# A change to a kernel

A Trainium2 kernel in Tile. Each change is traced through the code before it is run; then its result is given, and at the end why.

## The inputs

From the reference program:

~~~python
D_MODEL = 1024
BATCH = 1
SEQ = 512
DEPTH = 2
CTX_LEN = 256
GRID_W = 64
N_EVEN = (DEPTH + 1) // 2
N_ODD = DEPTH // 2
EPS = 1e-6
NA_HEADS = 8
NA_DIM = 64
NA_WIN_R = 8
NA_WIN_C = 16
A_W = NA_HEADS * NA_DIM
DN_HEADS = 4
DN_DIM = 128
DN_W = DN_HEADS * DN_DIM
DN_CHUNK = 64
CONV_K = 3
ROPE_BASE = 10000.0
EVEN_IN = 3 * A_W + 4 * DN_W + 4 * DN_HEADS
GM_HALF = 3 * D_MODEL
GM_GROUPS = 8
GM_CHUNK = 128
D_FF = 4 * D_MODEL
kernel_name = 'hybrid_na_gdn_gmlp_diffusion_block'
_drawn_inputs = setup_inputs
def setup_inputs(seed: int = 0) -> dict:
    key = jax.random.key(seed)
    ks = jax.random.split(key, 24)
    f32 = jnp.float32
    D = D_MODEL
    def nrm(k, shape, s):
        return jax.random.normal(k, shape, f32) * s
    x = nrm(ks[0], (BATCH, SEQ, D), 1.0)
    c = nrm(ks[1], (BATCH, D), 1.0)
    ctx = nrm(ks[2], (BATCH, CTX_LEN, D), 1.0)
    c_ctx = nrm(ks[3], (D,), 1.0)
    w_ada = nrm(ks[4], (DEPTH, D, 6 * D), 0.5 * D ** -0.5)
    b_ada = nrm(ks[5], (DEPTH, 6 * D), 0.02)
    g_norm_mix = 1.0 + nrm(ks[6], (DEPTH, D), 0.02)
    g_norm_ffn = 1.0 + nrm(ks[7], (DEPTH, D), 0.02)
    w_in_even = nrm(ks[8], (N_EVEN, D, EVEN_IN), D ** -0.5)
    w_out_even = nrm(ks[9], (N_EVEN, A_W + DN_W, D), (A_W + DN_W) ** -0.5)
    na_rpb = nrm(ks[10], (N_EVEN, NA_HEADS, 2 * NA_WIN_R - 1, 2 * NA_WIN_C - 1), 0.1)
    dn_conv = nrm(ks[11], (N_EVEN, CONV_K, 3 * DN_W), CONV_K ** -0.5)
    dn_a_log = jnp.log(jax.random.uniform(ks[12], (N_EVEN, 2, DN_HEADS), f32, 1.0, 16.0))
    dt = jnp.exp(jax.random.uniform(ks[13], (N_EVEN, 2, DN_HEADS), f32, math.log(1e-3), math.log(1e-1)))
    dn_dt_bias = dt + jnp.log(-jnp.expm1(-dt))
    dn_g_out = 1.0 + nrm(ks[14], (N_EVEN, DN_DIM), 0.02)
    w_in_odd = nrm(ks[15], (N_ODD, D, 2 * GM_HALF), D ** -0.5)
    gm_g_v = 1.0 + nrm(ks[16], (N_ODD, GM_HALF), 0.02)
    gm_ws = nrm(ks[17], (N_ODD, GM_GROUPS, GM_CHUNK, GM_CHUNK), GM_CHUNK ** -0.5)
    gm_bs = 1.0 + nrm(ks[18], (N_ODD, GM_GROUPS, GM_CHUNK), 0.1)
    w_out_odd = nrm(ks[19], (N_ODD, GM_HALF, D), GM_HALF ** -0.5)
    w_ff1 = nrm(ks[20], (DEPTH, D, D_FF), D ** -0.5)
    w_ff2 = nrm(ks[21], (DEPTH, D_FF, D), D_FF ** -0.5)
    g_final = 1.0 + nrm(ks[22], (D,), 0.02)
    return {'x': x, 'c': c, 'ctx': ctx, 'c_ctx': c_ctx, 'w_ada': w_ada, 'b_ada': b_ada,
            'g_norm_mix': g_norm_mix, 'g_norm_ffn': g_norm_ffn, 'w_in_even': w_in_even,
            'w_out_even': w_out_even, 'na_rpb': na_rpb, 'dn_conv': dn_conv, 'dn_a_log': dn_a_log,
            'dn_dt_bias': dn_dt_bias, 'dn_g_out': dn_g_out, 'w_in_odd': w_in_odd, 'gm_g_v': gm_g_v,
            'gm_ws': gm_ws, 'gm_bs': gm_bs, 'w_out_odd': w_out_odd, 'w_ff1': w_ff1, 'w_ff2': w_ff2,
            'g_final': g_final}
def setup_inputs(seed=0):
    import zlib
    import numpy as np
    out = dict(_drawn_inputs(seed))
    spreads = {}
    factors = {'g_norm_mix': 6.904,
     'g_norm_ffn': 4.476,
     'na_rpb': 8.0,
     'dn_g_out': 8.0,
     'gm_g_v': 8.0,
     'gm_bs': 3.105,
     'g_final': 2.832}
    for name, (base, spread) in spreads.items():
        noise = np.random.default_rng([zlib.crc32(name.encode()), seed]).standard_normal(out[name].shape)
        drawn = base * np.exp(spread * noise) if base else spread * noise
        out[name] = __import__('jax').numpy.asarray(drawn.astype(out[name].dtype))
    for name, factor in factors.items():
        out[name] = (out[name] * factor).astype(out[name].dtype)
    return out
~~~

## The kernel

This version passes the check below. Parts that the changes do not touch are left out, as marked.

~~~python
from contextlib import ExitStack
import concourse.bass as bass
import concourse.tile as tile
from concourse import mybir
from concourse._compat import with_exitstack
F32 = mybir.dt.float32
F32R = mybir.dt.float32r
I32 = mybir.dt.int32
AF = mybir.ActivationFunctionType
ALU = mybir.AluOpType
AX = mybir.AxisListType
P = 128
T = 512
TC = 256
KD = 8
EPS = 1e-6
NEG = -1.0e30
NS = 3
FIRST, SECOND = range(0, 4), range(4, 8)
AHEAD = 2500
NSTEP = 8 * (16 * 256 + 16)
V_C, V_BADA, V_GMIX, V_GFFN, V_GFIN, V_CONV, V_GV, V_GO = 0, 16, 112, 128, 144, 152, 188, 212
V_N = 213
EVEN_TILES = [("ba", 0), ("dk", 0), ("dk", 1), ("dk", 2), ("dv", 0), ("ka", 0), ("dv", 1), ("dk", 3), ("dq", 0), ("dq", 1),
              ("va", 0), ("va", 1), ("ka", 1), ("qa", 0), ("qa", 1), ("dv", 2), ("dv", 3), ("dq", 2), ("dq", 3), ("qa", 2),
              ("va", 2), ("ka", 2), ("ka", 3), ("dg", 0), ("va", 3), ("dg", 1), ("dg", 2), ("qa", 3), ("dg", 3)]
EVEN_COL = {"ba": 3584, "qa": 0, "ka": 512, "va": 1024, "dq": 1536, "dk": 2048, "dv": 2560, "dg": 3072}
class Builder:
    def __init__(self, ctx, tc, d):
        self.tc, self.nc, self.d = tc, tc.nc, d
        mk = lambda **k: ctx.enter_context(tc.tile_pool(**k))
        self.const = mk(name="const", bufs=1)
        self.keep = mk(name="keep", bufs=1)
        self.raw = mk(name="raw", bufs=3)
        self.whi = mk(name="whi", bufs=3)
        self.wlo = mk(name="wlo", bufs=3)
        self.small = mk(name="small", bufs=6)
        self.dram = mk(name="dram", bufs=1, space=bass.MemoryType.DRAM)
        self.bg = []
        self.quiet = False
    def phase(self, ctx, sb, ps):
        tc = self.tc
        self.pool = ctx.enter_context(tc.tile_pool(name="ph", bufs=1, reuse_waits="tile"))
        self.ps = ctx.enter_context(tc.tile_pool(name="ps", bufs=1, space=bass.MemoryType.PSUM, reuse_waits="tile"))
        self.n_sb, self.n_ps = sb, ps
    KEEP = {"h": 24}
    def u(self, name, dt=F32, tag="t"):
        if tag in self.KEEP:
            return self.keep.tile([P, 512], dt, name=name, tag=tag, bufs=self.KEEP[tag])
        return self.pool.tile([P, 512], dt, name=name, tag=tag, bufs=self.n_sb[tag])
    def s(self, name, n=64):
        return self.small.tile([P, n], F32, name=name, tag=f"s{n}")
    def p(self, name, tag="pd"):
        return self.ps.tile([P, 512], F32, name=name, tag=tag, bufs=self.n_ps[tag])
    def stream_init(self):
        self.next_tile = 0
        self.split_engine = self.nc.gpsimd
        self.ready = []
        self.ahead = 0
    def _load(self, dma=None):
        w = self.raw.tile([P, 1024], F32, name="wraw", tag="w", bufs=2)
        self.load = (dma or self.nc.sync.dma_start)(out=w, in_=self.d["wall"][self.next_tile])
        self.next_tile += 1
        return w
    def _split(self, w, engine=None):
        hi = self.whi.tile([P, 1024], F32R, name="whi", tag="h")
        lo = self.wlo.tile([P, 1024], F32R, name="wlo", tag="l")
        self.nc.scalar.copy(out=hi, in_=w)
        (engine or self.split_engine).tensor_tensor(out=lo, in0=w, in1=hi.bitcast(F32), op=ALU.subtract)
        return hi, lo
    def _split_halves(self, w):
        out = []
        for o in (0, 512):
            hi, lo = self.u("whim", F32R, "m"), self.u("wlom", F32R, "m")
            self.nc.scalar.copy(out=hi, in_=w[:, o:o + 512])
            self.split_engine.tensor_tensor(out=lo, in0=w[:, o:o + 512], in1=hi.bitcast(F32), op=ALU.subtract)
            out += [hi, lo]
        return out
    def wtile(self, ticks=1, spare=False):
        while len(self.ready) < 2 and self.next_tile < self.d["wall"].shape[0]:
            with self.tc.high_priority(self.ahead):
                self.ready.append((self._split_halves if spare else self._split)(self._load()))
        if not self.quiet:
            for _ in range(ticks):
                self.tick()
        self.ahead = min(2 * self.ahead, AHEAD)
        return self.ready.pop(0)
    def tick(self):
        while self.bg:
            try:
                next(self.bg[0])
                return
            except StopIteration:
                self.bg.pop(0)
    def drain(self, job):
        while job in self.bg:
            self.tick()
    def mm3(self, out, wt, ks, h, c0=0, c1=T, first=True, last=True, k0=0):
        n = len(ks)
        for i, k in enumerate(ks):
            if len(wt) == 2:
                wh, wl = [t[:, (k0 + i) * P:(k0 + i + 1) * P] for t in wt]
            else:
                wh, wl = [t[:, (k0 + i) % 4 * P:((k0 + i) % 4 + 1) * P] for t in wt[(k0 + i) // 4 * 2:(k0 + i) // 4 * 2 + 2]]
            hh, hl = h(k, c0, c1)
            self.nc.tensor.matmul(out=out, lhsT=wh, rhs=hh, start=(first and i == 0), stop=False)
            self.nc.tensor.matmul(out=out, lhsT=wh, rhs=hl, start=False, stop=False)
            self.nc.tensor.matmul(out=out, lhsT=wl, rhs=hh, start=False, stop=(last and i == n - 1))
    def rsqrt_steps(self, y, v, n, cubic=False):
        nc = self.nc
# ... lines 111 to 113 left out
        yield nc.vector.tensor_scalar(out=y.bitcast(I32), in0=t.bitcast(I32), scalar1=-1.0,
                                      scalar2=float(0x5F3759DF), op0=ALU.mult, op1=ALU.add)
        for _ in range(1 if cubic else 3):
            yield nc.vector.tensor_tensor(out=t, in0=y, in1=y, op=ALU.mult)
            yield nc.vector.scalar_tensor_tensor(out=t, in0=t, scalar=-0.5, in1=v, op0=ALU.mult, op1=ALU.mult)
# ... lines 119 to 126 left out
    def rsqrt(self, v, n):
        y = self.s("rsy")[:, 0:n]
        for _ in self.rsqrt_steps(y, v, n, True):
            pass
        return y
    def mean_square(self, acc, c0, c1, n_feat, last=None):
        nc = self.nc
        n = (c1 - c0) // P
        st = self.p("st", "pt")
        parts = [acc] if last is None else [acc, last]
        for c in range(n):
            for i, t in enumerate(parts):
# ... lines 139 to 144 left out
    def rstd(self, acc, c0, c1, n_feat, last=None):
        return self.rsqrt(self.mean_square(acc, c0, c1, n_feat, last), (c1 - c0) // P)
    def bcast(self, r):
        nc = self.nc
        n = r.shape[-1]
        rb = self.p("rb", "pt")
        for c in range(n):
            nc.tensor.matmul(out=rb[:, c * P:(c + 1) * P], lhsT=r[:, c:c + 1].to_broadcast([P, P]), rhs=self.ident,
                             start=True, stop=True)
        return rb
    def sq_acc(self, x, acc, c0, c1, first, tag="t", engine=None):
        nc = self.nc
        if first:
            nc.scalar.activation(out=acc[:, c0:c1], in_=x[:, c0:c1], func=AF.Square)
        else:
            sq = self.u("sq", tag=tag)
            nc.scalar.activation(out=sq[:, c0:c1], in_=x[:, c0:c1], func=AF.Square)
            (engine or nc.vector).tensor_tensor(out=acc[:, c0:c1], in0=acc[:, c0:c1], in1=sq[:, c0:c1], op=ALU.add)
    def modulate(self, x, rb, gsc, sh, hi, lo):
        nc = self.nc
        n = x.shape[-1]
        t = self.u("modt")[:, 0:n]
        nc.vector.scalar_tensor_tensor(out=t, in0=x, scalar=gsc, in1=rb, op0=ALU.mult, op1=ALU.mult)
        nc.scalar.activation(out=hi, in_=t, func=AF.Identity, bias=sh)
        nc.vector.scalar_tensor_tensor(out=lo, in0=t, scalar=sh, in1=hi.bitcast(F32), op0=ALU.add,
                                       op1=ALU.subtract)
    def ada_job(self, l, i, out, sc_g=None):
        nc = self.nc
        acc = self.small.tile([P, 2, KD], F32, name="adaacc", tag="adaacc", bufs=2)
        for m in range(KD):
            w = self.raw.tile([P, 1024], F32, name="araw", tag="a")
            with self.tc.issue_after(self.load.ins):
                nc.sync.dma_start(out=w, in_=self.d["adat"][l, i * KD + m])
            for k in range(2):
                ks = slice(k * 512, (k + 1) * 512)
                nc.vector.tensor_tensor_reduce(out=w[:, ks], in0=w[:, ks], in1=self.silrow[:, ks], scale=1.0, scalar=0.0,
                                               op0=ALU.mult, op1=ALU.add, accum_out=acc[:, k, m:m + 1])
            if m < KD - 1:
# ... lines 183 to 189 left out
    def ada(self, l, i, name, g=None):
        out = self.const.tile([P, KD], F32, name=name)
        job = self.ada_job(l, i, out, g)
        self.bg.append(job)
        def get():
            self.drain(job)
            return out
        return get
    def gscale(self, sc, g, name):
        out = self.const.tile([P, KD], F32, name=name)
        self.nc.vector.scalar_tensor_tensor(out=out, in0=sc, scalar=1.0, in1=g, op0=ALU.add, op1=ALU.mult)
        return out
    def start(self):
        nc, d = self.nc, self.d
        self.stream_init()
        self.vec = self.const.tile([P, V_N], F32, name="vec")
        nc.scalar.dma_start(out=self.vec, in_=d["vec"])
        self.silrow = self.const.tile([P, 1024], F32, name="silrow")
        self.silrow_c = self.pool.tile([P, 1024], F32, name="silrow_c", tag="zb", bufs=2)
        self.ident = self.const.tile([P, P], F32, name="ident")
        nc.scalar.dma_start(out=self.ident, in_=d["cst"][:, 0:P])
        self.ones = self.const.tile([P, P], F32, name="ones")
# ... lines 212 to 214 left out
        xc = [self.pool.tile([P, 1024], F32, name=f"xc{i}", tag="kv", bufs=2) for i in range(2)]
        xc = [xc[i // 2][:, (i % 2) * 512:(i % 2 + 1) * 512] for i in range(4)]
        rows = ((self.silrow, d["c"][0:1024]), (self.silrow_c, d["c"][1024:2048]))
        for k in range(KD):
            nc.sync.dma_start(out=x[k], in_=d["x"][:, k])
            if k < 2:
                nc.sync.dma_start(out=rows[k][0][0:1], in_=rows[k][1].partition_broadcast(1))
        n0 = 3
        wsc, wsh, raws = [], [], []
        def load_scale(k):
            wsc.append([self.u("scraw", tag="g") for i in range(2)])
            for i in range(2):
                nc.sync.dma_start(out=wsc[k][i], in_=d["ada0"][k, i])
        def load_shift(k):
            if k % 2 == 0:
                t = self.raw.tile([P, 1024], F32, name="shraw", tag="a")
                nc.sync.dma_start(out=t, in_=d["adat"][0, k])
                wsh.append([t[:, 0:512], t[:, 512:1024]])
            else:
                wsh.append([self.u("shraw", tag="y") for i in range(2)])
                for i in range(2):
                    nc.sync.dma_start(out=wsh[k][i], in_=d["adat"][0, k, :, i * 512:(i + 1) * 512])
        load_scale(0)
        for k in range(KD):
            if k > 0:
                load_scale(k)
            if k < n0:
                raws.append(self._load())
            load_shift(k)
            if k == n0:
                for i in range(4):
                    nc.sync.dma_start(out=xc[i], in_=d["ctx"][:, i])
        w4 = self._load()
        pa, pr = self.p("pa", "pg"), self.p("pr", "pg")
        acc = self.u("acc", tag="c")
        rb_x, rb_c = self.u("rbx", tag="c"), self.u("rbc", tag="c")
        self.hh = [self.u(f"hh{k}", F32R, "h") for k in range(KD)]
        self.hl = [self.u(f"hl{k}", F32R, "h") for k in range(KD)]
        self.ch = [self.u(f"ch{k}", F32R, "h") for k in range(4)]
        self.cl = [self.u(f"cl{k}", F32R, "h") for k in range(4)]
        self.first = [(self.p("pl"), self.p("pc", "pg")) for m in range(n0)]
        mod = self.const.tile([P, KD, 2, 2], F32, name="mod0")
        b1 = self.const.tile([P, KD], F32, name="b1")
        nc.vector.tensor_scalar(out=b1, in0=self.vec[:, V_BADA + KD:V_BADA + 2 * KD], scalar1=1.0, scalar2=None, op0=ALU.add)
        sa = self.const.tile([P, KD, 2, 2], F32, name="sha0")
        junk = self.u("junk", tag="cos")
        scrows = self.u("scrows", tag="tri")
        def scale_products(k):
            if k >= KD:
                return
            row = pr[0:2, (k % 4) * P:(k % 4 + 1) * P]
            for r in range(KD):
                nc.tensor.matmul(out=row, lhsT=self.silc[:, 2 * r:2 * r + 2], rhs=wsc[k][r // 4][:, (r % 4) * P:(r % 4 + 1) * P],
                                 start=(r == 0), stop=(r == KD - 1))
            nc.scalar.copy(out=scrows[0:2, (k % 4) * P:(k % 4 + 1) * P], in_=row)
        def scale_columns(k):
            nc.tensor.transpose(out=pa[:, 2 * k:2 * k + 2], in_=scrows[0:2, (k % 4) * P:(k % 4 + 1) * P], identity=self.ident[0:2, 0:2])
        def shift_products(k):
            for c, i in ((0, 0), (0, 1), (1, 0), (1, 1)):
                row = (self.silrow, self.silrow_c)[c][:, i * 512:(i + 1) * 512]
                nc.vector.tensor_tensor_reduce(out=junk, in0=wsh[k][i], in1=row, scale=1.0, scalar=0.0,
                                               op0=ALU.mult, op1=ALU.add, accum_out=sa[:, k, i, c:c + 1])
        def modulation(k):
            nc.vector.scalar_tensor_tensor(out=mod[:, k, 0], in0=sa[:, k, 0], scalar=self.vec[:, V_BADA + k:V_BADA + k + 1],
                                           in1=sa[:, k, 1], op0=ALU.add, op1=ALU.add)
            nc.vector.tensor_scalar(out=mod[:, k, 1], in0=pa[:, 2 * k:2 * k + 2], scalar1=b1[:, k:k + 1],
                                    scalar2=self.vec[:, V_GMIX + k:V_GMIX + k + 1], op0=ALU.add, op1=ALU.mult)
        lat = [(x[k], rb_x, self.hh[k], self.hl[k]) for k in range(KD)]
        cut = lambda t, k: t[k // 2][:, (k % 2) * TC:(k % 2 + 1) * TC]
        cx = [(cut(xc, k), rb_c[:, 0:TC], cut(self.ch, k), cut(self.cl, k)) for k in range(KD)]
        def normalise(xk, rb, hi, lo):
            nc.gpsimd.tensor_tensor(out=xk, in0=xk, in1=rb, op=ALU.mult)
        def apply(k, c, xk, rb, hi, lo):
            t = dict(scale=mod[:, k, 1, c:c + 1], bias=mod[:, k, 0, c:c + 1])
            nc.scalar.activation(out=hi, in_=xk, func=AF.Identity, **t)
            if c == 0:
                nc.scalar.activation(out=xk, in_=xk, func=AF.Identity, **t)
            else:
                nc.vector.tensor_scalar(out=xk, in0=xk, scalar1=t["scale"], scalar2=t["bias"], op0=ALU.mult, op1=ALU.add)
        def low(xk, rb, hi, lo):
            (nc.gpsimd if lo.shape[-1] == T else nc.vector).tensor_tensor(out=lo, in0=xk, in1=hi.bitcast(F32), op=ALU.subtract)
        def project(m, k, c, h, n):
            if 0 <= k < KD:
                w = tuple(z[:, k * P:(k + 1) * P] for z in wts[m])
                self.mm3(self.first[m][c][:, 0:n], w, [k], h, 0, n, first=(k == 0), last=(k == KD - 1))
        sb = [self.p("sb", t) for t in ("pd", "pd", "pd", "pg")]
        halves = [row[:, i * 512:(i + 1) * 512] for row, _ in rows for i in range(2)]
        for ps, h in zip(sb, halves):
            nc.tensor.matmul(out=ps, lhsT=self.ones[0:1], rhs=h[0:1], start=True, stop=True)
        for k in range(KD):
            self.sq_acc(x[k], acc, 0, T, k == 0, tag="c")
        nc.scalar.activation(out=self.silc, in_=self.silc, func=AF.Silu)
        for i in range(3):
            nc.scalar.activation(out=halves[i], in_=sb[i], func=AF.Silu)
        r = self.rstd(acc, 0, T, 1024)
        wts = [self._split(raws[0], nc.gpsimd)]
        nc.scalar.activation(out=halves[3], in_=sb[3], func=AF.Silu)
        scale_products(0)
        rb = self.bcast(r)
        scale_columns(0)
        nc.scalar.copy(out=rb_x, in_=rb)
        shift_products(0)
        modulation(0)
        wts.append(self._split(raws[1], nc.vector))
        scale_products(1)
        scale_columns(1)
        normalise(*lat[0])
        normalise(*lat[1])
        apply(0, 0, *lat[0])
        low(*lat[0])
        shift_products(1)
        modulation(1)
        wts.append(self._split(raws[2], nc.vector))
        for k in range(KD):
            if k + 2 < KD:
                normalise(*lat[k + 2])
                scale_products(k + 2)
                shift_products(k + 2)
            project(0, k, 0, self.h_lat, T)
            if k + 2 < KD:
                scale_columns(k + 2)
                modulation(k + 2)
            if k + 1 < KD:
                apply(k + 1, 0, *lat[k + 1])
                low(*lat[k + 1])
            project(1, k, 0, self.h_lat, T)
            project(2, k - 1, 0, self.h_lat, T)
            if k == 3:
                sq = [self.u("sqc", tag="c") for i in range(4)]
                for i in range(4):
                    nc.scalar.activation(out=sq[i], in_=xc[i], func=AF.Square)
            if k == 5:
                for i, j in ((0, 1), (2, 3), (0, 2)):
                    nc.vector.tensor_tensor(out=sq[i], in0=sq[i], in1=sq[j], op=ALU.add)
                nc.vector.tensor_tensor(out=sq[0][:, 0:TC], in0=sq[0][:, 0:TC], in1=sq[0][:, TC:2 * TC], op=ALU.add)
                hi4 = self.raw.tile([P, 1024], F32R, name="whi4", tag="a")
                nc.scalar.copy(out=hi4, in_=w4)
            if k == 6:
                r = self.rstd(sq[0], 0, TC, 1024)
            if k == 7:
                nc.scalar.copy(out=rb_c[:, 0:TC], in_=self.bcast(r)[:, 0:TC])
                lo4 = self.raw.tile([P, 1024], F32R, name="wlo4", tag="a")
                nc.vector.tensor_tensor(out=lo4, in0=w4, in1=hi4.bitcast(F32), op=ALU.subtract)
                self.fourth = hi4, lo4
                for i in range(2):
                    normalise(*cx[i])
                    apply(i, 1, *cx[i])
                    low(*cx[i])
        project(2, KD - 1, 0, self.h_lat, T)
        for k in range(KD):
            if k + 2 < KD:
                normalise(*cx[k + 2])
                apply(k + 2, 1, *cx[k + 2])
                low(*cx[k + 2])
            for m in range(n0):
                project(m, k, 1, self.h_ctx, TC)
        self.ahead = 200
    def h_lat(self, k, c0, c1):
        return self.hh[k][:, c0:c1], self.hl[k][:, c0:c1]
    def h_ctx(self, k, c0, c1):
        o = (k % 2) * TC
        return self.ch[k // 2][:, o + c0:o + c1], self.cl[k // 2][:, o + c0:o + c1]
    def weave(self, streams):
        hop = 0.2
        clock = dict.fromkeys("PADG", 0.0)
        self.events = {}
        self.queue = 0.0
# ... lines 382 to 407 left out
    def dma(self, out, in_):
        self.queue = self.t = max(self.queue, self.t)
        self.queue += 0.45
        return self.nc.sync.dma_start(out=out, in_=in_)
    def signal(self, key, value=True, after=0.0):
        self.events[key] = value, self.t + after
        self.news = True
    def wait(self, key):
        while key not in self.events:
            yield None
        value, t = self.events[key]
        if t > self.t:
            yield "", t - self.t
        return value
    def take(self, tag):
        while not self.tokens[tag]:
            yield None
        t = self.tokens[tag].pop(0)
        if t > self.t:
            yield "", t - self.t
    def give(self, tag, after=0.0):
        self.tokens[tag] = sorted(self.tokens[tag] + [self.t + after])
        self.news = True
    def tu(self, name, tag, dt=F32):
        yield from self.take(tag)
        return self.u(name, dt, tag)
    def tp(self, name, tag):
        yield from self.take(tag)
        return self.p(name, tag)
    def weights(self):
        n0 = self.next_tile
        self.signal(("w", n0 - 1), self.fourth)
        for i in range(n0, len(EVEN_TILES) + 6):
            yield from self.take("w")
# ... lines 442 to 444 left out
            hi = self.whi.tile([P, 1024], F32R, name="whi", tag="h")
            lo = self.wlo.tile([P, 1024], F32R, name="wlo", tag="l")
            self.nc.scalar.copy(out=hi, in_=w)
            yield "A", 1.05
            self.nc.gpsimd.tensor_tensor(out=lo, in0=w, in1=hi.bitcast(F32), op=ALU.subtract)
            yield "G", 2.5
            self.give("w")
            if i < len(EVEN_TILES) + 4:
                self.signal(("w", i), (hi, lo))
            else:
                self.ready.append((hi, lo))
    def dense(self):
        for (kind, j), (pl, pc) in zip(EVEN_TILES, self.first):
            self.signal((kind, j), pl)
            self.signal((kind, j, "c"), pc)
        for i in range(len(self.first), len(EVEN_TILES)):
# ... lines 461 to 467 left out
            if kind in ("dk", "dv", "ka", "va"):
                pc = yield from self.tp("pc", "pd")
                for k in range(0, KD, 2):
                    for kk in (k, k + 1):
                        self.mm3(pc[:, 0:TC], wt, [kk], self.h_ctx, 0, TC, first=(kk == 0), last=(kk == KD - 1), k0=kk)
                    yield "P", 0.7
                self.signal((kind, j, "c"), pc)
            for tag in ("a", "a") if i == 3 else ("whi",):
                self.give(tag)
    def conv(self, key, n, tile_i, name, ptag="pd"):
# ... lines 478 to 480 left out
        w = self.vec[:, V_CONV + 3 * tile_i:V_CONV + 3 * tile_i + 3]
        nc.scalar.activation(out=out[:, 0:n], in_=ps[:, 0:n], func=AF.Copy, scale=w[:, 1:2])
        yield "A", 0.16 + n / 1150
        nc.vector.scalar_tensor_tensor(out=out[:, 1:n], in0=ps[:, 0:n - 1], scalar=w[:, 0:1], in1=out[:, 1:n],
# ... lines 485 to 489 left out
        self.give(ptag)
        nc.scalar.activation(out=out[:, 0:n], in_=out[:, 0:n], func=AF.Silu)
        yield "A", 0.16 + n / 1150
        return out
    def to_tokens(self, y, n, name, tag="pt"):
        tp = yield from self.tp(name, tag)
        for c in range(n // P):
            self.nc.tensor.transpose(out=tp[:, c * P:(c + 1) * P], in_=y[:, c * P:(c + 1) * P],
                                     identity=self.ident)
        yield "P", n / 1190
        return tp
    def sumsq_heads(self, tp, n, ss):
        sq = yield from self.tu("sqh", "sc")
        self.nc.scalar.activation(out=sq[:, 0:n], in_=tp[:, 0:n], func=AF.Square)
        yield "A", 0.16 + n / 1150
        self.nc.vector.tensor_reduce(out=ss, in_=sq[:, 0:n].rearrange("p (c d) -> p c d", d=P), axis=AX.X, op=ALU.add)
        yield "D", 0.15 + n / 960
        self.give("sc")
    def rope(self, tp, name):
# ... lines 509 to 516 left out
        for s in range(2):
            nc.vector.tensor_tensor(out=xv[:, :, s], in0=tv[:, :, 1 - s], in1=sv[:, :, s], op=ALU.mult)
            yield "D", 0.43
        nc.gpsimd.tensor_tensor(out=out, in0=out, in1=xs, op=ALU.add)
        yield "G", 1.2
        self.give("sc")
        return out
    def scale_heads(self, x, r, n):
        self.nc.vector.tensor_tensor(out=x.rearrange("p (c d) -> p c d", d=P), in0=x.rearrange("p (c d) -> p c d", d=P),
                                     in1=r.unsqueeze(2).to_broadcast([P, n, P]), op=ALU.mult)
        yield "D", 0.15 + n * P / 960
    def spill(self, g, t, which, n0, step, heads):
        kv = self.kv[g]
        for i, o in heads:
            dst = bass.AP(kv.tensor, kv.offset + n0 * P * 512 + which * 256 + i * P, [[512, P], [P * 512, step], [1, P]])
            self.dma(out=dst, in_=t[:, o:o + step * P].rearrange("p (c d) -> p c d", d=P))
    def rsqrt_woven(self, v, n, name):
        y = self.small.tile([P, 16], F32, name=name, tag="rs", bufs=3)[:, 0:n]
        for _ in self.rsqrt_steps(y, v, n):
            yield "D", 0.15
        return y
    def dn_keys(self, g):
        nc = self.nc
        ss = self.small.tile([P, 16], F32, name="ssk", tag="ss", bufs=3)
        kl = []
        for i in range(2):
            y = yield from self.conv(("dk", 2 * g + i), T, 4 + 2 * g + i, "ycv")
            yc = yield from self.conv(("dk", 2 * g + i, "c"), TC, 4 + 2 * g + i, "ycc", "pg" if g == 0 else "pd")
            if i == 0:
                if g > 0:
# ... lines 547 to 550 left out
            yield from self.sumsq_heads(tp, T, ss[:, 4 * i:4 * i + 4])
            kl.append((yield from self.rope(tp, "ktok")))
            self.give("pt")
            tc_ = yield from self.to_tokens(yc, TC, "tkc")
            self.give("y")
            yield from self.sumsq_heads(tc_, TC, ss[:, 8 + 2 * i:10 + 2 * i])
            nc.scalar.copy(out=kc[:, i * TC:(i + 1) * TC], in_=tc_[:, 0:TC])
            yield "A", 0.38
            self.give("pt")
# ... lines 560 to 563 left out
        for x, rr, sp in ((kl[0], r[:, 0:4], (2, 4, ((0, 0),))), (kl[1], r[:, 4:8], (2, 4, ((1, 0),))),
                          (kc, r[:, 8:12], (0, 2, ((0, 0), (1, TC))))):
            yield from self.scale_heads(x, rr, 4)
            self.spill(g, x, 0, *sp)
# ... lines 568 to 574 left out
        def f(n, i):
            if n < 2:
                o = i * TC + n * P
                return kT[2][:, o:o + P]
            return kT[i][:, (n - 2) * P:(n - 1) * P]
# ... lines 580 to 605 left out
    def dn_queries(self, g):
        nc = self.nc
        ss = self.small.tile([P, 16], F32, name="ssq", tag="ss", bufs=3)
# ... lines 609 to 639 left out
        ad = self.dram.tile([4, P, 512], F32, name=f"ad{g}")
# ... lines 641 to 656 left out
    def dn_gates(self):
        nc, d = self.nc, self.d
        mk = lambda name: self.const.tile([P, 48], F32, name=name)
        par = self.const.tile([P, 16], F32, name="dnpar")
# ... lines 661 to 665 left out
        nc.scalar.copy(out=bl[0:16], in_=pl[0:16])
        yield "A", 0.6
        self.give("pd")
        nc.scalar.copy(out=bc_[0:16, 0:TC], in_=pc[0:16, 0:TC])
# ... lines 670 to 724 left out
        nc.scalar.copy(out=self.gam, in_=pg[:, 0:48])
# ... lines 726 to 729 left out
        gs = self.small.tile([P, P], F32, name="gamT", tag="gamT", bufs=1)
        nc.scalar.copy(out=gs[0:48], in_=gt[0:48, 0:P])
        yield "A", 0.2
        self.give("pt")
        self.gd = self.dram.tile([48, P], F32, name="gd")
# ... lines 735 to 747 left out
    def gcol(n, dd, h):
        return dd * 24 + n * 4 + h
    def dn_matrices(self, g):
        nc = self.nc
        ndt = self.dram.tile([12 * NSTEP], F32, name=f"nd{g}")
        nd = lambda t, dd: bass.AP(ndt.tensor, ndt.offset + t * NSTEP + dd * P, [[256, P], [6 * NSTEP, 2], [1, P]])
        ed = self.dram.tile([2, 2, P, 512], F32, name=f"ed{g}")
        up, lo = self.tri[:, 2 * P:3 * P], self.tri[:, 3 * P:4 * P]
        sl = lambda t, n, i: t[:, ((n % 2) * 2 + i) * P:((n % 2) * 2 + i + 1) * P]
        yield from self.wait("gd")
        for m in range(3):
            E = []
# ... lines 760 to 801 left out
    def dn_base(self, g):
# ... lines 803 to 806 left out
        mk = lambda n: self.raw.tile([P, 1024], F32, name=n, tag="a")
        zd = self.dram.tile([96, 1024], F32, name=f"zd{g}")
# ... lines 809 to 812 left out
        n0 = nd(0, 0)
# ... lines 814 to 825 left out
        nc.scalar.copy(out=nb[bw], in_=raw[bw].rearrange("p s a b -> p s b a"))
# ... lines 827 to 857 left out
        zb = self.pool.tile([P, 1536], F32, name="zb", tag="zb", bufs=2)
# ... lines 859 to 898 left out
    ORDER = ((0, 1, 2, 3, 4, 5), (1, 0, 5, 4, 3, 2))
    def dn_inverses(self, g):
        nc = self.nc
        nd = yield from self.wait(("nd", g))
        def load(t):
            yield from self.take("nr")
            N = self.nm[t % 2]
            d4 = lambda dd: nd(t, dd)
            for b in range(0, P, 64):
                f, e = slice(b, b + 32), slice(b + 32, b + 64)
                self.dma(out=N[f, 0, :, e], in_=d4(0)[f, :, e])
                self.dma(out=N[e, 0, :, f], in_=d4(1)[e, :, f])
            f, e = slice(0, 64), slice(64, P)
            self.dma(out=N[f, 1, :, e], in_=d4(0)[f, :, e])
            self.dma(out=N[e, 1, :, f], in_=d4(1)[e, :, f])
            return N
# ... lines 915 to 919 left out
        N = yield from load(0)
        for t in range(6):
# ... lines 922 to 927 left out
            W = yield from self.tu("W", "g")
# ... lines 929 to 976 left out
            N = nxt
        self.give("zb")
        self.signal(("inverses", g))
    def dn_scan(self, g):
# ... lines 981 to 987 left out
        def load(t):
            yield from self.take("kv")
            kvt = self.pool.tile([P, 2, 2, 256], F32, name="kvt", tag="kv", bufs=2)
            for dd in range(2):
                self.dma(out=kvt[:, dd], in_=self.kv[g][order[dd][t]].rearrange("p (a f) -> p a f", a=2))
            return kvt
        def load_a(t):
            if not 2 <= t <= 5:
                return None
            ads = []
            for dd in range(2):
                ads.append((yield from self.wait(("ad", g, order[dd][t]))))
            yield from self.take("ar")
            A = self.u("Ar", tag="ar")
            for dd in range(2):
                ds = slice(dd * 256, (dd + 1) * 256)
                self.dma(out=A[:, ds], in_=ads[dd][:, ds])
            return A
        S = None
        nxt = yield from load(0)
        for t in range(6):
# ... lines 1009 to 1021 left out
            A = yield from load_a(t)
# ... lines 1023 to 1033 left out
            Z = yield from self.wait(("Z", g, t))
# ... lines 1035 to 1047 left out
            if t < 5:
# ... lines 1049 to 1052 left out
                S = yield from self.tu("S", "g")
# ... lines 1054 to 1188 left out
    def att_gates(self):
        self.gd_ = self.dram.tile([4, P, 512], F32, name="gated")
        for j in range(4):
            pl = yield from self.wait(("dg", j))
            gt = yield from self.tu("gateT", "y")
            self.nc.scalar.activation(out=gt, in_=pl, func=AF.Silu)
            yield "A", 0.6
            self.give("pd")
            self.dma(out=self.gd_[j], in_=gt)
            self.give("y", 2.0)
            self.signal(("gated", j), True, 2.5)
    def att_heads(self):
# ... lines 1201 to 1205 left out
        for h in range(8):
# ... lines 1207 to 1228 left out
            bm = self.pool.tile([P, 768], F32, name="bm", tag="bm", bufs=2)
# ... lines 1230 to 1239 left out
    def attention(self, lane, lanes):
        nc = self.nc
        for u in range(lane, 32, lanes):
            h, b = divmod(u, 4)
            j, po = h // 2, 64 * (h % 2)
            (vt, cx), O, (kh, kl, kc, qq), bm = yield from self.wait(("head", h))
            S = yield from self.tp("S", "pd")
            q = qq[:, b * P:(b + 1) * P]
            def score(o, *parts):
                for i, k in enumerate(parts):
                    nc.tensor.matmul(out=S[:, o:o + k.shape[-1]], lhsT=q, rhs=k, start=(i == 0), stop=(i == 1))
# ... lines 1251 to 1260 left out
            sm = self.small.tile([P, 8], F32, name="sm", tag="sm", bufs=6)
# ... lines 1262 to 1272 left out
            PT = yield from self.tu("PT", "c")
# ... lines 1274 to 1287 left out
    def att_finish(self):
        nc = self.nc
        for j in range(4):
# ... lines 1291 to 1298 left out
            O = self.events["head", 2 * j][0][1]
# ... lines 1300 to 1313 left out
    def dn_finish(self, g):
        nc = self.nc
        yield from self.wait(("o", g, 5))
        ss = self.small.tile([P, 16], F32, name="sso", tag="ss", bufs=3)
# ... lines 1318 to 1357 left out
    def ada_woven(self):
# ... lines 1359 to 1363 left out
        def load():
            if todo:
                i, m = todo.pop(0)
                yield from self.take("a")
                w = self.raw.tile([P, 1024], F32, name="araw", tag="a")
                self.dma(out=w, in_=self.d["adat"][0, i * KD + m])
                held.append((w, self.t + 3.5))
        yield from load()
        yield from load()
        for i, out, g in jobs:
            acc = self.small.tile([P, 2, KD], F32, name="adaacc", tag="adaacc", bufs=2)
# ... lines 1375 to 1392 left out
    def release_h(self):
        yield from self.wait(("va", 3, "c"))
        yield from self.wait(("dv", 3, "c"))
        for _ in range(8):
            self.give("h")
        for kind in ("dq", "dg", "qa"):
            yield from self.wait((kind, 3))
        for _ in range(16):
            self.give("h")
    def wait_output(self, ks):
        for key in ([("att", j) for j in range(4)] if ks[0] == 0 else [("finish", g) for g in range(2)]):
            yield from self.wait(key)
    def load_residual(self):
        yield from self.wait(("att", 2) if FIRST[0] == 0 else ("finish", 0))
        x = []
        for k in range(KD):
            if k % 4 == 0:
                if k == 4:
                    yield from self.wait(("att", 3) if FIRST[0] == 0 else ("finish", 0))
                while len(self.tokens["h"]) < 4:
                    yield None
# ... lines 1414 to 1421 left out
    def h_out(self, k, c0=0, c1=T):
        return self.ah[k][:, c0:c1], self.al[k][:, c0:c1]
# ... lines 1424 to 1442 left out
    def even_mixer(self):
# ... lines 1444 to 1446 left out
        self.beside16, self.beside32 = [self.const.tile([P, P], F32, name=f"beside{n}") for n in (16, 32)]
        self.row16 = self.const.tile([P, 2], F32, name="row16")
        self.n16 = self.const.tile([P, 12, P], F32, name="n16")
        self.zz = [self.const.tile([P, 2, 2, P], F32, name=f"zz{i}") for i in range(2)]
        self.nm = [self.pool.tile([P, 2, 2, P], F32, name=f"nm{i}", tag=f"nm{i}", bufs=1) for i in range(2)]
# ... lines 1452 to 1460 left out
        self.kv = [self.dram.tile([6, P, 512], F32, name=f"kvd{g}") for g in range(2)]
        self.kd_, self.vd = [self.dram.tile([4, P, n], F32, name=m) for n, m in ((1536, "kad"), (768, "vad"))]
        self.qd = self.dram.tile([4, 2, P, 512], F32, name="qad")
# ... lines 1464 to 1467 left out
        self.gt1, self.sh2, self.gsc2 = [self.const.tile([P, KD], F32, name=n) for n in ("gt1", "sh2", "gsc2")]
        L = 4
# ... lines 1470 to 1476 left out
    def even_out(self, then):
        def weights(m):
            if m % 2 == 0:
                self.wt = self.wtile(0)
            return [([w[:, (m % 2) * 512:(m % 2 + 1) * 512] for w in self.wt], SECOND)]
        self.begin_stats()
        self.residual_out(weights, self.h_out, self.gt1, KD, 4, then)
    def begin_stats(self):
        self.acc = self.u("accx")
    def add_residual(self, ps, m, gate, c0, c1, stats):
        self.nc.vector.scalar_tensor_tensor(out=self.x[m][:, c0:c1], in0=ps, scalar=gate[:, m:m + 1],
                                            in1=self.x[m][:, c0:c1], op0=ALU.mult, op1=ALU.add)
        if stats and m == KD - 1:
            self.last = self.u("sq", tag="d")
            self.nc.scalar.activation(out=self.last[:, c0:c1], in_=self.x[m][:, c0:c1], func=AF.Square)
        elif stats:
            self.sq_acc(self.x[m], self.acc, c0, c1, m == 0, "d")
    def residual_out(self, weights, h, gate, n_m, n_half, then=None):
        stats = then is not None
        def run(ps, parts, c0, c1):
            for i, (wt, ks) in enumerate(parts):
                self.mm3(ps, wt, ks, h, c0, c1, first=(i == 0), last=(i == len(parts) - 1))
# ... lines 1499 to 1502 left out
        rb = {}
# ... lines 1504 to 1516 left out
    def norm_in(self, gsc, sh):
        def half(rb, c0, c1):
            if c0 == 0:
                self.hh = [self.u(f"nh{k}", F32R, "h") for k in range(KD)]
                self.hl = [self.u(f"nl{k}", F32R, "h") for k in range(KD)]
            for k in range(KD):
                self.modulate(self.x[k][:, c0:c1], rb[:, 0:c1 - c0], gsc()[:, k:k + 1], sh()[:, k:k + 1],
                              self.hh[k][:, c0:c1], self.hl[k][:, c0:c1])
        return half
    def start_halves(self, n, done):
        held = []
        for m in range(n):
            held.append((m, self.wtile(spare=(m == 2)), self.p("pf")))
        for c0 in (0, 256):
            for m, wt, ps in held:
                self.mm3(ps[:, c0:c0 + 256], wt, range(KD), self.h_lat, c0, c0 + 256)
                done(m, ps[:, c0:c0 + 256], c0, c0 + 256)
        self.quiet = False
    def mlp(self, gate_fn, then):
        nc = self.nc
        GH = 16
# ... lines 1538 to 1541 left out
            def act(m, ps, c0, c1):
                r = self.u("rel")[:, c0:c1]
                nc.scalar.activation(out=r, in_=ps, func=AF.Relu)
                nc.scalar.activation(out=ah[m][:, c0:c1], in_=r, func=AF.Square)
                sq = self.u("sqm")[:, c0:c1]
                nc.vector.tensor_tensor(out=sq, in0=r, in1=r, op=ALU.mult)
                nc.vector.tensor_tensor(out=al[m][:, c0:c1], in0=sq, in1=ah[m][:, c0:c1].bitcast(F32), op=ALU.subtract)
# ... lines 1549 to 1566 left out
    def odd_mixer(self, gate_fn, then):
# ... lines 1568 to 1600 left out
        GH = 8
        gate = None
        for grp in range(3):
# ... lines 1604 to 1638 left out
            else:
                self.residual_out(w2, a, gate, KD, 0)
    def finish(self, rb, c0, c1):
        nc, d = self.nc, self.d
        for k in range(KD):
            nc.vector.scalar_tensor_tensor(out=self.x[k][:, c0:c1], in0=self.x[k][:, c0:c1],
                                           scalar=self.vec[:, V_GFIN + k:V_GFIN + k + 1], in1=rb[:, 0:c1 - c0],
                                           op0=ALU.mult, op1=ALU.mult)
            nc.sync.dma_start(out=d["out"][:, k, c0:c1], in_=self.x[k][:, c0:c1])
# ... lines 1648 to 1666 left out
def block_kernel(ctx, tc, d):
    Builder(ctx, tc, d).build()
# ... lines 1669 to 1711 left out
    bias = np.zeros((8, 16, 8, 32, 8), np.float32)
# ... lines 1713 to 1727 left out
    def mlp(l):
        w1, w2 = a["w_ff1"][l], a["w_ff2"][l]
        out = []
        for g in range(2):
            out += [lhs(w1, (g * 16 + m) * P) for m in range(16)]
            for m in range(KD):
                out += [lhs(w2, m * P, g * 16), lhs(w2, m * P, g * 16 + 8)]
        return out
# ... lines 1736 to 1747 left out
_OUT = (P, KD, T)
def kernel(**inputs):
# ... lines 1750 to 1754 left out
    for name, a in _lay_out(inputs).items():
        arrays[f"in_{name}_dram"] = a
        d[name] = nc.dram_tensor(f"in_{name}_dram", a.shape, F32, kind="ExternalInput").ap()
    d["out"] = nc.dram_tensor("out_0_dram", _OUT, F32, kind="ExternalOutput").ap()
# ... lines 1759 to 1764 left out
~~~

## The check

Each version is built for the chip and then run in the instruction-level simulator with its race detector on. The run must end, and the outputs must be finite and agree with the reference within bounds. A version can fail by a data race, a semaphore race, a deadlock, NaN or inf, wrong values, a read of memory that it has not written, or a refusal by the build. The simulator fills memory that was never written with NaN and refuses most reads of bytes that still belong to an earlier tile. Tile gives a tile its slot at its first write; tiles of one tag take their slots in the order in which the code first writes them, while other ready work may be reordered; a deadlock over slots is found when the kernel is built. The race detector takes semaphore waits and drains, with what follows from them, as order. Queue order serves between TensorE's matmuls and transposes, except in the row-tile case below; on another engine it does not order a compute instruction's write after an earlier compute instruction's read, whatever the distance. It also counts as data races, when nothing orders them, two engines on one PSUM bank and 32-partition quadrant, reads included; two matmuls from different row tiles of one tiling mode into one bank and quadrant; and two Pool instructions in which different Q7 cores both read or both write the same 16 partitions, the cores being counted from each operand's start partition. A wait on an engine's compute instruction covers its earlier compute instructions. Most reads of SBUF or PSUM bytes last written under another tensor's name are refused, padding included.

## Change 1, to the kernel above

~~~diff
--- before.py
+++ after.py
@@ -238,16 +238,15 @@
         for k in range(KD):
             if k > 0:
                 load_scale(k)
+            load_shift(k)
             if k < n0:
                 raws.append(self._load())
-            load_shift(k)
-            if k == n0:
+            if k == n0 + 2:
                 for i in range(4):
                     nc.sync.dma_start(out=xc[i], in_=d["ctx"][:, i])
         w4 = self._load()
         pa, pr = self.p("pa", "pg"), self.p("pr", "pg")
         acc = self.u("acc", tag="c")
-        rb_x, rb_c = self.u("rbx", tag="c"), self.u("rbc", tag="c")
         self.hh = [self.u(f"hh{k}", F32R, "h") for k in range(KD)]
         self.hl = [self.u(f"hl{k}", F32R, "h") for k in range(KD)]
         self.ch = [self.u(f"ch{k}", F32R, "h") for k in range(4)]
@@ -279,20 +278,14 @@
                                            in1=sa[:, k, 1], op0=ALU.add, op1=ALU.add)
             nc.vector.tensor_scalar(out=mod[:, k, 1], in0=pa[:, 2 * k:2 * k + 2], scalar1=b1[:, k:k + 1],
                                     scalar2=self.vec[:, V_GMIX + k:V_GMIX + k + 1], op0=ALU.add, op1=ALU.mult)
-        lat = [(x[k], rb_x, self.hh[k], self.hl[k]) for k in range(KD)]
         cut = lambda t, k: t[k // 2][:, (k % 2) * TC:(k % 2 + 1) * TC]
-        cx = [(cut(xc, k), rb_c[:, 0:TC], cut(self.ch, k), cut(self.cl, k)) for k in range(KD)]
-        def normalise(xk, rb, hi, lo):
-            nc.gpsimd.tensor_tensor(out=xk, in0=xk, in1=rb, op=ALU.mult)
-        def apply(k, c, xk, rb, hi, lo):
-            t = dict(scale=mod[:, k, 1, c:c + 1], bias=mod[:, k, 0, c:c + 1])
-            nc.scalar.activation(out=hi, in_=xk, func=AF.Identity, **t)
-            if c == 0:
-                nc.scalar.activation(out=xk, in_=xk, func=AF.Identity, **t)
-            else:
-                nc.vector.tensor_scalar(out=xk, in0=xk, scalar1=t["scale"], scalar2=t["bias"], op0=ALU.mult, op1=ALU.add)
-        def low(xk, rb, hi, lo):
-            (nc.gpsimd if lo.shape[-1] == T else nc.vector).tensor_tensor(out=lo, in0=xk, in1=hi.bitcast(F32), op=ALU.subtract)
+        def product(k, c, xk, rb, hi, lo):
+            nc.vector.scalar_tensor_tensor(out=xk, in0=xk, scalar=mod[:, k, 1, c:c + 1], in1=rb, op0=ALU.mult, op1=ALU.mult)
+        def high(k, c, xk, rb, hi, lo):
+            nc.scalar.activation(out=hi, in_=xk, func=AF.Identity, bias=mod[:, k, 0, c:c + 1])
+        def low(k, c, xk, rb, hi, lo):
+            nc.vector.scalar_tensor_tensor(out=lo, in0=xk, scalar=mod[:, k, 0, c:c + 1], in1=hi.bitcast(F32),
+                                           op0=ALU.add, op1=ALU.subtract)
         def project(m, k, c, h, n):
             if 0 <= k < KD:
                 w = tuple(z[:, k * P:(k + 1) * P] for z in wts[m])
@@ -306,40 +299,39 @@
         nc.scalar.activation(out=self.silc, in_=self.silc, func=AF.Silu)
         for i in range(3):
             nc.scalar.activation(out=halves[i], in_=sb[i], func=AF.Silu)
+        scale_products(0)
+        shift_products(0)
         r = self.rstd(acc, 0, T, 1024)
         wts = [self._split(raws[0], nc.gpsimd)]
         nc.scalar.activation(out=halves[3], in_=sb[3], func=AF.Silu)
-        scale_products(0)
-        rb = self.bcast(r)
         scale_columns(0)
-        nc.scalar.copy(out=rb_x, in_=rb)
-        shift_products(0)
         modulation(0)
-        wts.append(self._split(raws[1], nc.vector))
+        rb_x = self.bcast(r)
+        lat = [(x[k], rb_x, self.hh[k], self.hl[k]) for k in range(KD)]
+        product(0, 0, *lat[0])
+        high(0, 0, *lat[0])
+        low(0, 0, *lat[0])
         scale_products(1)
         scale_columns(1)
-        normalise(*lat[0])
-        normalise(*lat[1])
-        apply(0, 0, *lat[0])
-        low(*lat[0])
+        wts.append(self._split(raws[1], nc.vector))
         shift_products(1)
         modulation(1)
         wts.append(self._split(raws[2], nc.vector))
         for k in range(KD):
+            if k + 1 < KD:
+                product(k + 1, 0, *lat[k + 1])
+                high(k + 1, 0, *lat[k + 1])
+                low(k + 1, 0, *lat[k + 1])
             if k + 2 < KD:
-                normalise(*lat[k + 2])
                 scale_products(k + 2)
                 shift_products(k + 2)
             project(0, k, 0, self.h_lat, T)
             if k + 2 < KD:
                 scale_columns(k + 2)
                 modulation(k + 2)
-            if k + 1 < KD:
-                apply(k + 1, 0, *lat[k + 1])
-                low(*lat[k + 1])
             project(1, k, 0, self.h_lat, T)
             project(2, k - 1, 0, self.h_lat, T)
-            if k == 3:
+            if k == 4:
                 sq = [self.u("sqc", tag="c") for i in range(4)]
                 for i in range(4):
                     nc.scalar.activation(out=sq[i], in_=xc[i], func=AF.Square)
@@ -352,20 +344,19 @@
             if k == 6:
                 r = self.rstd(sq[0], 0, TC, 1024)
             if k == 7:
-                nc.scalar.copy(out=rb_c[:, 0:TC], in_=self.bcast(r)[:, 0:TC])
+                rb_c = self.bcast(r)
                 lo4 = self.raw.tile([P, 1024], F32R, name="wlo4", tag="a")
                 nc.vector.tensor_tensor(out=lo4, in0=w4, in1=hi4.bitcast(F32), op=ALU.subtract)
                 self.fourth = hi4, lo4
-                for i in range(2):
-                    normalise(*cx[i])
-                    apply(i, 1, *cx[i])
-                    low(*cx[i])
+                cx = [(cut(xc, k), rb_c[:, 0:TC], cut(self.ch, k), cut(self.cl, k)) for k in range(KD)]
+                for f in (product, high, low):
+                    for i in range(2):
+                        f(i, 1, *cx[i])
         project(2, KD - 1, 0, self.h_lat, T)
         for k in range(KD):
             if k + 2 < KD:
-                normalise(*cx[k + 2])
-                apply(k + 2, 1, *cx[k + 2])
-                low(*cx[k + 2])
+                for f in (product, high, low):
+                    f(k + 2, 1, *cx[k + 2])
             for m in range(n0):
                 project(m, k, 1, self.h_ctx, TC)
         self.ahead = 200
~~~

### Trace

**Step 1. The diff, hunk by hunk.**
- Load loop: `load_shift(k)` moves ahead of `self._load()`, and the four `xc` loads move from k == 3 to k == 5. Sync queue; tags "a", "y", "w", "kv".
- `rb_x, rb_c` leave SBUF tag "c".
- `normalise`/`apply`/`low` become `product` (DVE), `high` (ACT) and `low` (DVE). They touch `x`, `xc`, `mod`, `hh`/`hl`, `ch`/`cl`.
- Prologue: `scale_products(0)` and `shift_products(0)` move above `rstd`. `modulation(0)` now precedes `bcast`. `rb_x` is the PSUM tile from `bcast` (tag "pt"). `wts.append(self._split(raws[1], nc.vector))` moves later.
- Latent loop: product, high and low of k+1 move to the top; the `sqc` squares move from k == 3 to k == 4.
- Context part: `rb_c` is the PSUM tile from `bcast`; `cx` is built at k == 7; the three operations run in a stage-by-stage order.

**Step 2. Sync queue order against the slots.** Tag "w" has `bufs=2`. Loads run raws[0], raws[1], raws[2], w4. The load of raws[2] needs the split of raws[0] done, and that split needs raws[0], loaded before it. In front of the split of raws[1], which the load of w4 needs, stand product, low and modulation of 0 and `scale_products(1)`, fed by x, wsc[0], wsh[0] and wsc[1], whose loads are all issued before w4. Tag "a" (pool `raw`, bufs 3) holds t0, t2, t4; t6 needs `shift_products(0)`, then hi4 needs `shift_products(2)` (loop k = 0) and lo4 `shift_products(4)` (loop k = 2). The last two lie earlier in the code than the tile that needs them; `shift_products(0)` is traced after the load of t6, but the loads that it reads are issued before that one. The counts for "g" and "y" are in `build`, left out. The readers of those tiles still come in rising k, so the loads show no cycle here.

**Step 3. The later `xc` load.** Do the squares at k == 4 wait on a load that waits on them? The load sits behind scale and shift 0 to 5 on the sync queue. Those tiles wait at most on products for smaller k; products for k = 6 are traced in trip 4 before the squares, and k = 5 in trip 3. No loop forms. `_split` of raws[2], which the queue also passes, comes before the loop.

**Step 4. `rb_x` kept in PSUM.** The bank is written by the four `bcast` matmuls and read by `product` for k = 0 through 7, the last at trip k = 6. The next "pt" tiles are `st` in `rstd(sq[0], ...)`, traced later in trip 6, and `rb` at k == 7. Even one slot would see its last reader traced first. `product` has one PSUM tensor input, `in1=rb`; `xk` is SBUF and the scalar is an SBUF column. The Trainium skill's PSUM page allows VectorE at most one PSUM tensor input, so the operand is legal. GpSimd no longer sees the row factor, so its ban on PSUM is not met.

**Step 5. Arithmetic of the new chain.** `product` gives x·scale·rstd in place, `high` adds the bias and rounds to F32R, and `low` computes (xk + bias) − hi. That is the old pair of high and low parts with the multiplications in another order. ACT reads xk and DVE reads it again; nothing rewrites xk for that k in the printed lines. Values agree up to rounding.

**Step 6. What feeds `shift_products(0)` in its new place.** The function runs `for c, i in ((0, 0), (0, 1), (1, 0), (1, 1))` and reads `(self.silrow, self.silrow_c)[c][:, i * 512:(i + 1) * 512]` on all 128 partitions. Its fourth trip reads `silrow_c[:, 512:1024]`.

Who writes those bytes? `rows` is (silrow, silrow_c), and `halves = [... for row, _ in rows for i in range(2)]` gives:
- halves[0] = silrow[:, 0:512]
- halves[1] = silrow[:, 512:1024]
- halves[2] = silrow_c[:, 0:512]
- halves[3] = silrow_c[:, 512:1024]

The DMA `out=rows[k][0][0:1]` fills partition 0 only. The ones-matmul spreads the row over 128 partitions of `sb`, and the Silu activation writes the half back on all partitions.

**Step 7. Order of that write and that read.** The new code reads:
- `for i in range(3): nc.scalar.activation(out=halves[i], ...)`
- `scale_products(0)`
- `shift_products(0)`
- `r = self.rstd(...)`, then the split of raws[0]
- `nc.scalar.activation(out=halves[3], in_=sb[3], func=AF.Silu)`

The loop covers halves 0, 1 and 2. The fourth trip of `shift_products(0)` is traced two statements before halves[3] is produced. Before the change, the halves[3] activation came ahead of `shift_products(0)`, which is why the passing code could leave it out of the loop of three.

**Step 8. Can scheduling mend it?** Tile takes dependencies from trace order: the DVE read comes first, so the later ACT write becomes a write after a read and is made to wait for it. The reverse order cannot arise. This also means there is no data race on the half; the order is fixed, and wrong.

**Step 9. What the read finds.** Partitions 1 to 127 of silrow_c[:, 512:1024] have no printed writer before it. `silrow_c` is the first printed tile of tag "zb" in the "ph" pool. Lines 212 to 214 are left out, where `silc` and `x` must be set up; no printed line fills silrow_c there, and the matmul spreading of partition 0 would have no purpose had it been filled. Partition 0 holds the raw condition, not its Silu. The simulator has NaN in the unwritten bytes, and unless the read is refused first, they go through `accum_out=sa[:, 0, 1, 1:2]` into `mod[:, 0, 0, 1]`, the context shift for k = 0.

**Step 10. Remaining places.** `scale_products(0)` reads `silc`, whose Silu is traced just above it. `scale_columns(0)` still follows the copy into `scrows`. `shift_products(1)` and later follow halves[3] and are sound. Tag "c" only loses two tiles.

**Step 11. Weighing.** The fault is certain on every schedule: `shift_products(0)` reads half of silrow_c before anything has written 127 of its partitions. It comes in the prologue, ahead of all else that the diff touches. The naming lies between a read of unwritten memory and the NaN it would spread; the read itself is met first. The forecast is a failure at that read.

Verdict before the run: it reads memory that it has not written, or goes out of bounds (chance of passing: 3 in 100).

### Result

The version read memory that it had not written, or went out of bounds.

~~~text
RuntimeError: Attempt to read data for sbuf tensor silrow_c_86 (id: 8) accessed memory that's partially uninitialized
~~~

## Why change 1 failed

Another version passed the same check. Against the failing version:

~~~diff
--- before.py
+++ after.py
@@ -297,13 +297,12 @@
         for k in range(KD):
             self.sq_acc(x[k], acc, 0, T, k == 0, tag="c")
         nc.scalar.activation(out=self.silc, in_=self.silc, func=AF.Silu)
-        for i in range(3):
+        for i in range(4):
             nc.scalar.activation(out=halves[i], in_=sb[i], func=AF.Silu)
         scale_products(0)
         shift_products(0)
         r = self.rstd(acc, 0, T, 1024)
         wts = [self._split(raws[0], nc.gpsimd)]
-        nc.scalar.activation(out=halves[3], in_=sb[3], func=AF.Silu)
         scale_columns(0)
         modulation(0)
         rb_x = self.bcast(r)
~~~

The change moved `shift_products(0)` above `r = self.rstd(acc, 0, T, 1024)`, but left `nc.scalar.activation(out=halves[3], in_=sb[3], func=AF.Silu)` below it. The loop `for i in range(3)` writes only halves[0] to halves[2]. `halves[3]` is `silrow_c[:, 512:1024]`. The pair `(1, 1)` in `shift_products` reads exactly that slice, on 128 partitions.

Until that activation runs, the only printed write to the slice is the DMA into `rows[k][0][0:1]`, one partition. So 127 partitions are unwritten, which fits "partially uninitialized" on `silrow_c_86`. The message names the tensor, not the instruction. Between the place where the passing version writes `halves[3]` and the place where the failing one does, only `shift_products(0)` reads that slice, and moving the write ahead of it is the whole difference, so that read is the one refused. In the code before the change, the activation stood ahead of `shift_products(0)`.

The repair's `for i in range(4)` writes all four halves before the products, and the separate activation goes. That cures the order of the data; it does not merely quiet the check.

The deciding rule comes from the check's description and the message: most reads of unwritten bytes are refused, this one among them. A chip would be harmed too (not run): Tile derives its dependencies from the traced accesses, so the read is kept ahead of the later write, and stale bytes would enter `sa[:, 0, 1, 1:2]` and then the context shift in `mod`.

The trace in hindsight. Steps 6 to 9 decided it: the fourth pair reads `silrow_c[:, 512:1024]` before the Silu that spreads it. Recounted, four halves of 512 columns, a loop covering three, and 127 of 128 partitions without a printed writer all hold; the activation is the third statement after `shift_products(0)`, with two between them, so the "two statements before" of step 7 is one short. Step 11 is also wrong that the read comes "ahead of all else that the diff touches": the reordered load loop and the moved `scale_products(0)` stand before it in the code. Neither slip touches the forecast.

Step 2 left the "g" and "y" counts to `build`, and step 9 rested partly on left-out lines 212 to 214; the message settles the latter, since the tensor was still partly unwritten when read. The pass of the other version fits steps 2 to 5, which found no fault in slots, the PSUM operand or the arithmetic, in the simulator only. No second fault was named.

To carry over. When a consumer is moved earlier, list every slice it reads over all its loop trips and find the write of each above the new place, above all where one write of a set stands apart from its loop.
